# A change to a kernel

A Trainium2 kernel in Tile for eight cores. Each change is traced through the code before it is run; then its result is given, and at the end why.

## The inputs

From the reference program:

~~~python
D_MODEL = 2048
BATCH = 1
SEQ = 512
DEPTH = 1
GRID_W = 64
CTX_LEN = 256
D_MIX = D_MODEL
D_S5 = D_MIX // 2
D_CONV = D_MIX - D_S5
S5_GROUP = 16
S5_GROUPS = D_S5 // S5_GROUP
S5_STATE = 64
N_DIR = 2
CONV_WIDTH = 3
D_IN = 2 * D_S5 + 4 * D_CONV
DEEPNORM_ALPHA = (2.0 * DEPTH) ** 0.25
DEEPNORM_BETA = (8.0 * DEPTH) ** -0.25
LN_EPS = 1e-6
DT_MIN = 1e-3
DT_MAX = 1e-1
kernel_name = 'hybrid_s5_shortconv_deepnorm_dit'
_drawn_inputs = setup_float32
def setup_float32(seed: int = 0) -> dict:
    key = jax.random.key(0)
    ks = jax.random.split(key, 24)
    f32 = jnp.float32
    def nrm(k, shape, s):
        return s * jax.random.normal(k, shape, f32)
    s5_a = (DEPTH, N_DIR, S5_GROUPS, S5_STATE)
    s5_b = (DEPTH, N_DIR, S5_GROUPS, S5_STATE, S5_GROUP)
    s5_c = (DEPTH, N_DIR, S5_GROUPS, S5_GROUP, S5_STATE)
    n_idx = jnp.arange(S5_STATE, dtype=f32)
    return {
        'x': nrm(ks[0], (BATCH, SEQ, D_MODEL), 1.0),
        'c': nrm(ks[1], (BATCH, D_MODEL), 1.0),
        'ctx': nrm(ks[2], (BATCH, CTX_LEN, D_MODEL), 1.0),
        'c_ctx': nrm(ks[3], (D_MODEL,), 1.0),
        'w_ada': nrm(ks[4], (DEPTH, D_MODEL, 3 * D_MODEL), 0.5 * D_MODEL ** -0.5),
        'b_ada': nrm(ks[5], (DEPTH, 3 * D_MODEL), 0.02),
        'w_in': nrm(ks[6], (DEPTH, D_MODEL, D_IN), D_MODEL ** -0.5),
        's5_a_re': -0.5 + nrm(ks[7], s5_a, 0.01),
        's5_a_im': math.pi * n_idx + nrm(ks[8], s5_a, 0.01),
        's5_log_dt': jax.random.uniform(ks[9], (DEPTH, N_DIR, S5_GROUPS), f32,
                                        math.log(DT_MIN), math.log(DT_MAX)),
        's5_b_re': nrm(ks[10], s5_b, (2 * S5_GROUP) ** -0.5),
        's5_b_im': nrm(ks[11], s5_b, (2 * S5_GROUP) ** -0.5),
        's5_c_re': nrm(ks[12], s5_c, S5_STATE ** -0.5),
        's5_c_im': nrm(ks[13], s5_c, S5_STATE ** -0.5),
        's5_d': nrm(ks[14], (DEPTH, D_S5), 1.0),
        'w_glu': nrm(ks[15], (DEPTH, D_S5, D_S5), D_S5 ** -0.5),
        'b_glu': nrm(ks[16], (DEPTH, D_S5), 0.02),
        'conv_w': nrm(ks[17], (DEPTH, CONV_WIDTH, D_CONV), CONV_WIDTH ** -0.5),
        'conv_b': nrm(ks[18], (DEPTH, D_CONV), 0.02),
        'w_out': nrm(ks[19], (DEPTH, D_MIX, D_MODEL), DEEPNORM_BETA * D_MIX ** -0.5),
        'ln_g': 1.0 + nrm(ks[20], (DEPTH, D_MODEL), 0.02),
        'ln_b': nrm(ks[21], (DEPTH, D_MODEL), 0.02),
    }
def setup_float32(seed=0):
    import zlib
    import numpy as np
    out = dict(_drawn_inputs(seed))
    spreads = {}
    factors = {'ctx': 64.0,
     'c_ctx': 64.0,
     'b_ada': 6.986,
     's5_a_re': 64.0,
     's5_a_im': 64.0,
     's5_log_dt': 64.0,
     's5_b_re': 64.0,
     's5_b_im': 64.0,
     's5_c_re': 64.0,
     's5_c_im': 64.0,
     'w_glu': 6.407,
     'b_glu': 64.0,
     'conv_b': 32.255,
     'ln_g': 8.265,
     'ln_b': 7.949}
    for name, (base, spread) in spreads.items():
        noise = np.random.default_rng([zlib.crc32(name.encode()), seed]).standard_normal(out[name].shape)
        drawn = base * np.exp(spread * noise) if base else spread * noise
        out[name] = __import__('jax').numpy.asarray(drawn.astype(out[name].dtype))
    for name, factor in factors.items():
        out[name] = (out[name] * factor).astype(out[name].dtype)
    return out
def setup_inputs():
    return {k: jnp.asarray(v).astype(jnp.bfloat16) for k, v in setup_float32(0).items()}
~~~

## The kernel

This version passes the check below.

~~~python
import math
from concourse import mybir
import concourse.bass as bass
from concourse.masks import make_identity
from concourse.libnrt import (
    PhysicalAddress,
    get_dma_mask_from_physical,
    logical_to_physical_core_id,
)
from concourse.kernels.custom_comms.operand import DstId, remote_transfer
BF = mybir.dt.bfloat16
F32 = mybir.dt.float32
ALU = mybir.AluOpType
AF = mybir.ActivationFunctionType
AX = mybir.AxisListType
GROUPS = [list(range(8))]
ALPHA = 2.0 ** 0.25
EPS = 1e-6
MAGIC = 12582912.0
TWO_PI = 6.2831850
SH8 = ("core_a", "core_b", "hbm")
def input_shard_spec():
    return {
        "ctx": (None, SH8, None),
        "s5_a_re": (None, None, SH8, None),
        "s5_a_im": (None, None, SH8, None),
        "s5_log_dt": (None, None, SH8),
        "s5_b_re": (None, None, SH8, None, None),
        "s5_b_im": (None, None, SH8, None, None),
        "s5_c_re": (None, None, SH8, None, None),
        "s5_c_im": (None, None, SH8, None, None),
        "s5_d": (None, SH8),
        "w_glu": (None, None, SH8),
        "b_glu": (None, SH8),
        "conv_w": (None, None, SH8),
        "conv_b": (None, SH8),
        "w_out": (None, None, SH8),
        "ln_g": (None, SH8),
        "ln_b": (None, SH8),
    }
def kernel(tc, ins, outs):
    nc = tc.nc
    with (
        nc.allow_low_precision(reason="bf16 activations"),
        nc.allow_non_contiguous_dma(reason="parameter layouts"),
        tc.sbuf_pool(name="sb", bufs=1) as sb,
        tc.psum_pool(name="pm", bufs=2) as pm,
        tc.psum_pool(name="pb", bufs=1) as pb,
    ):
        _body(tc, nc, ins, outs[0], sb, pm, pb)
def _sync_dep(tc, later, earlier, why):
    tc.add_manual_dep(
        later.ins,
        earlier.ins.name,
        mybir.DependencyInfo(mybir.DependencyClass.Sync, mybir.DependencyReason.DATA),
        reason=why,
    )
def _body(tc, nc, ins, out, sb, pm, pb):
    def st(shape, dt, name, tag=None):
        return sb.tile(shape, dt, name=name, tag=tag or name)
    xg = [st([128, 8, 4, 96], BF, f"xg{i}") for i in range(4)]
    mall = st([128, 8, 4, 2], F32, "mall")
    Gall = st([128, 8, 512], BF, "Gall")
    Ocv = [st([128, 8, 256], BF, f"Ocv{i}") for i in range(2)]
    Os5 = [st([128, 8, 256], BF, f"Os5{i}") for i in range(2)]
    vall = [st([128, 8, 6], F32, f"vall{i}") for i in range(4)]
    shared = [t[:] for t in (*xg, mall, Gall, *Ocv, *Os5, *vall)]
    E = mybir.EngineType
    with (
        tc.collective(replica_groups=GROUPS, shared_outs=shared, sems=20) as cc,
        tc.manual_schedule(engines={E.PE, E.Activation, E.DVE, E.Pool, E.SP}),
    ):
        _inner(tc, nc, ins, out, sb, pm, pb, st, cc, xg, mall, Gall, Ocv, Os5, vall)
def _inner(tc, nc, ins, out, sb, pm, pb, st, cc, xg, mall, Gall, Ocv, Os5, vall):
    V, S, G, T = nc.vector, nc.scalar, nc.gpsimd, nc.tensor
    free = list(cc.sems)
    oall = [t[:].rearrange("p r k n -> p (r k n)")[:, 0:2048].rearrange("p (r c) -> p r c", r=8) for t in xg]
    HALVES = (slice(0, 8), slice(8, 16))
    NP = 9
    def bank(tag, shape, dt, name):
        return pb.tile(shape, dt, name=name, tag=tag)
    def tt(eng, out_, a, b, op):
        return eng.tensor_tensor(out_, a, b, op)
    def allgather(dst, src, pattern):
        recv = free.pop(0)
        inc = cc.remote_dma_broadcast_einops(dst, src, remote_sem=recv, repeat=pattern)
        trig = cc.triggers[-1]
        cc.wait_inc(recv, inc, acquire=[dst])
        return trig
    def send_to_first(parts):
        slots = [free.pop(0) for _ in parts]
        for arm in tc.SwitchCoreId([mybir.EngineType.Pool], n=256):
            first = arm.logical - arm.logical % 8
            def phys(r):
                return logical_to_physical_core_id(first + r, arm.node_id_4, trn_type="TRN2")
            me, rank, dst = arm.pa.phys, arm.logical % 8, phys(0)
            pa = PhysicalAddress.from_phys(dst)
            arrivals = sum(bin(get_dma_mask_from_physical(phys(r), dst)).count("1") for r in range(1, 8))
            for (n, pr), slot in zip(parts, slots):
                if rank != 0:
                    cc.remote_dma_fused([
                        remote_transfer(
                            dst_ids=[DstId(rid=pa.rid, pnc=pa.pnc)],
                            dma_engine_mask=get_dma_mask_from_physical(me, dst),
                            remote_sem=slot.sem, src=oall[n][pr, 0, :], dst=oall[n][pr, rank, :],
                        )
                    ])
                else:
                    cc.wait_inc(slot, arrivals, acquire=[oall[n][pr]])
    xs = st([96, 2048], BF, "xs")
    prow = st([22, 128], BF, "prow")
    ldt = st([8, 2], BF, "ldt")
    rows = st([32, 128], BF, "rows")
    barow = st([4, 128], BF, "barow")
    btr = st([16, 2, 64, 16], BF, "btr")
    cn = st([128, 2, 2, 64], BF, "cn")
    dcol = st([128, 1], BF, "dcol")
    wg = st([128, 8, 128], BF, "wg")
    wa = [st([128, 16, 256], BF, f"wa{s}") for s in range(2)]
    wu = st([128, 16, 128], BF, "w_u")
    wav = ins["w_ada"][0].rearrange("(k p) (s r c) -> p s k r c", p=128, s=3, r=8)
    w_in = ins["w_in"][0].rearrange("(k p) (s r c) -> p s k r c", p=128, s=6, r=8)
    bav = ins["b_ada"][0].rearrange("(s r b p) -> s r b p", s=3, r=8, b=2)
    xr = ins["x"][0].rearrange("(r t) d -> r t d", r=8)
    pid = nc.sync.partition_id()
    nc.scalar.dma_start(out=xs[0:32, :], in_=ins["ctx"][0])
    nc.scalar.dma_start(out=prow[0:8, :], in_=ins["s5_a_re"][0].rearrange("d (a b) p -> (d a) (b p)", b=2))
    nc.scalar.dma_start(out=prow[8:16, :], in_=ins["s5_a_im"][0].rearrange("d (a b) p -> (d a) (b p)", b=2))
    nc.scalar.dma_start(out=rows[0:16, :], in_=ins["c"][0].rearrange("(k p) -> k p", p=128))
    nc.scalar.dma_start(out=rows[16:32, :], in_=ins["c_ctx"][:].rearrange("(k p) -> k p", p=128))
    G.dma_start(out=ldt[:], in_=ins["s5_log_dt"][0].rearrange("d (a b) -> (d a) b", b=2))
    def slab_part(t, s, ks):
        return nc.sync.dma_start(
            out=t[:, ks, :], in_=w_in[:, s, ks, bass.ds(pid, 1), :].rearrange("p k r c -> p k (r c)")
        )
    def ada_part(s, dst, ks):
        return nc.sync.dma_start(
            out=dst[:, ks, :], in_=wav[:, s, ks, bass.ds(pid, 1), :].rearrange("p k r c -> p k (r c)")
        )
    slabs = {"zs": st([128, 16, 128], BF, "w_zs")}
    QUARTERS = [slice(4 * i, 4 * i + 4) for i in range(4)]
    nc.sync.dma_start(out=xs[32:96, :], in_=xr[bass.ds(pid, 1), :, :].rearrange("r t d -> (r t) d"))
    for ks in HALVES:
        ada_part(0, wa[0], ks)
    for s in range(2):
        nc.sync.dma_start(out=barow[2 * s : 2 * s + 2, :], in_=bav[s, bass.ds(pid, 1)].rearrange("r b p -> (r b) p"))
    for ks in HALVES:
        ada_part(1, wa[1], ks)
    slab_part(wu, 0, QUARTERS[0])
    for ri, nm in enumerate(("s5_c_re", "s5_c_im")):
        nc.sync.dma_start(out=cn[:, :, ri, :], in_=ins[nm][0].rearrange("d g h p -> (g h) d p"))
    for ri, nm in enumerate(("s5_b_re", "s5_b_im")):
        nc.sync.dma_start(out=btr[8 * ri : 8 * ri + 8], in_=ins[nm][0].rearrange("d (a b) p h -> (d a) b p h", b=2))
    warm = st([1, 1], F32, "warm")
    ident = st([128, 128], BF, "ident")
    make_identity(nc, ident[:])
    ramp = st([128, 96], F32, "ramp")
    G.iota(ramp[:], pattern=[[1, 96]], base=0, channel_multiplier=0,
           allow_small_or_imprecise_dtypes=True)
    mhalf = st([128, 4], F32, "mhalf")
    G.memset(mhalf[:], -0.5)
    qpi = st([128, 1], F32, "qpi")
    G.memset(qpi[:], 1.5707962)
    epsc = st([128, 1], F32, "epsc")
    G.memset(epsc[:], EPS)
    S.activation(warm[:], mhalf[0:1, 0:1], AF.Exp)
    pidx = st([128, 1], mybir.dt.int32, "pidx")
    G.iota(pidx[:], pattern=[[0, 1]], base=0, channel_multiplier=1)
    G.dma_start(out=dcol[:], in_=ins["s5_d"][0].rearrange("(p o) -> p o", o=1))
    G.dma_start(out=prow[16:19, :], in_=ins["conv_w"][0])
    G.dma_start(out=prow[19:20, :], in_=ins["conv_b"][:])
    G.dma_start(out=prow[20:21, :], in_=ins["b_glu"][:])
    R = st([128, 2, 8, 16, 16], BF, "R")
    Rv = [R[:, ri].rearrange("p (i d a) m h -> p d i a (m h)", i=2, d=2) for ri in range(2)]
    for ri in range(2):
        G.memset(Rv[ri][:, 0, :, :, 128:256], 0.0)
        G.memset(Rv[ri][:, 1, :, :, 0:128], 0.0)
    def uord(ap):
        return ap.rearrange("p (d i a) -> p i d a", d=2, i=2)
    def uview(ap):
        return ap.rearrange("p (i d a) -> p i d a", d=2, i=2)
    ldx = st([8, 2, 64], BF, "ldx")
    scol = st([128, 24], F32, "scol")
    are, aim = scol[:, 0:8], scol[:, 8:16]
    dt_ = st([128, 8], F32, "dt")
    zr = st([128, 8], F32, "zr")
    tau = st([128, 8], F32, "tau")
    rnd = st([128, 8], F32, "rnd")
    tau8 = st([128, 8], F32, "tau8")
    xa = st([128, 2, 8, NP + 1], F32, "xa")
    ya = st([128, 2, 8, NP + 1], F32, "ya")
    ek = st([128, 8, NP], F32, "ek")
    th = st([128, 8], F32, "th")
    sa = st([128, 2, 8, NP + 1], F32, "sa")
    def frac(x, r):
        V.tensor_scalar(r, x, MAGIC, None, ALU.add)
        V.tensor_scalar(r, r, MAGIC, None, ALU.subtract)
        tt(V, x, x, r, ALU.subtract)
    def negfrac(y, x):
        V.tensor_scalar(y, x, MAGIC, None, ALU.add)
        return V.scalar_tensor_tensor(y, y, MAGIC, x, ALU.subtract, ALU.subtract)
    perm = st([96, 96], BF, "perm")
    V.tensor_copy(perm[:, 0:32], ident[0:96, 31::-1])
    V.tensor_copy(perm[:, 32:96], ident[0:96, 95:31:-1])
    hmask = st([128, 16], F32, "hmask")
    V.tensor_reduce(hmask[:], ident[:].rearrange("p (g h) -> p h g", h=16), AX.X, ALU.add)
    V.tensor_scalar(pidx[:], pidx[:], 16, 4, ALU.bitwise_and, ALU.logical_shift_right)
    gmask = st([128, 2], F32, "gmask")
    V.tensor_copy(gmask[:, 1:2], pidx[:])
    V.tensor_scalar(gmask[:, 0:1], gmask[:, 1:2], -1.0, 1.0, ALU.mult, ALU.add)
    V.tensor_copy(ldx[:], ldt[:].unsqueeze(2).to_broadcast([8, 2, 64]))
    pps = bank("b0", [128, 24], BF, "pps")
    T.transpose(pps[:, 16:24], ldx[:].rearrange("a b p -> a (b p)"), ident[0:8, 0:8])
    T.transpose(pps[:, 0:16], prow[0:16, :], ident[0:16, 0:16])
    tps = bank("b2", [128, 32], BF, "tps")
    T.transpose(tps[:], rows[:], ident[0:32, 0:32])
    bst = st([96, 4, 6], F32, "bst")
    bap = bank("b1", [128, 4], BF, "bap")
    T.transpose(bap[:], barow[:], ident[0:4, 0:4])
    def row_stats(i):
        V.bn_stats(bst[:, i, :], xs[:, 512 * i : 512 * (i + 1)])
    cT = st([128, 32], F32, "cT")
    cth = st([128, 32], F32, "cth")
    sT = st([128, 16, 2], BF, "sT")
    for q in range(4):
        row_stats(q)
    mv = st([96, 2], F32, "mv")
    V.bn_aggr(mv[:], bst[:].rearrange("p a s -> p (a s)"))
    rstd = st([96, 1], F32, "rstd")
    V.tensor_scalar(rstd[:], mv[:, 1:2], EPS, None, ALU.add)
    tt(G, rstd[:], rstd[:], mhalf[0:96, 0:1], ALU.pow)
    V.tensor_copy(cT[:], tps[:])
    S.activation(cth[:], cT[:], AF.Tanh, scale=0.5)
    for x in (2, 0, 1):
        V.tensor_copy(uview(scol[:, 8 * x : 8 * x + 8]), uord(pps[:, 8 * x : 8 * x + 8]))
        if x == 2:
            S.activation(dt_[:], scol[:, 16:24], AF.Exp)
    xn = st([96, 2048], BF, "xn")
    nbias = st([96, 1], F32, "nbias")
    V.scalar_tensor_tensor(nbias[:], mv[:, 0:1], -1.0, rstd[:], ALU.mult, ALU.mult)
    V.tensor_scalar(xn[:, 0:1024], xs[:, 0:1024], mv[:, 0:1], rstd[:], ALU.subtract, ALU.mult)
    S.activation(xn[:, 1024:2048], xs[:, 1024:2048], AF.Identity, scale=rstd[:], bias=nbias[:])
    V.scalar_tensor_tensor(cth[:], cth[:], 1.0, cT[:], ALU.add, ALU.mult)
    V.tensor_scalar(sT[:].rearrange("p k w -> p w k"), cth[:].rearrange("p (w k) -> p w k", w=2), 0.5, None, ALU.mult)
    tt(V, zr[:], are, dt_[:], ALU.mult)
    tt(V, ek[:], zr[:].unsqueeze(2).to_broadcast([128, 8, NP]),
       ramp[:, 0:NP].unsqueeze(1).to_broadcast([128, 8, NP]), ALU.mult)
    S.activation(ek[:], ek[:], AF.Exp)
    S.activation(th[:], zr[:], AF.Tanh, scale=0.5)
    V.scalar_tensor_tensor(tau[:], aim, 1.0 / (2.0 * math.pi), dt_[:], ALU.mult, ALU.mult)
    bacol = st([128, 4], F32, "bacol")
    V.tensor_copy(bacol[:], bap[:])
    V.tensor_scalar(bacol[:, 2:4], bacol[:, 2:4], 1.0, None, ALU.add)
    S.activation(warm[:], mhalf[0:1, 0:1], AF.Sin)
    xT = st([128, 16, 96], BF, "xT")
    xtp = [bank(f"b{4 + half}", [128, 8, 96], BF, f"xtp{half}") for half in range(2)]
    mps = [bank(f"b{(3, 2)[b]}", [128, 2, 2], F32, f"mps{b}") for b in range(2)]
    def mods(s, ks):
        for b in range(2):
            for k in range(ks.start, ks.stop):
                T.matmul(mps[b][:, s, :], wa[s][:, k, 128 * b : 128 * b + 128], sT[:, k, :],
                         start=(k == 0), stop=(k == 15))
    for k in range(16):
        if k == 8:
            mods(0, slice(0, 16))
        T.transpose(xtp[k // 8][:, k % 8, :], xn[:, 128 * k : 128 * k + 128], ident[0:96, 0:96])
    V.tensor_copy(xT[:, 0:8, :], xtp[0][:])
    frac(tau[:], rnd[:])
    V.tensor_scalar(tau8[:], tau[:], 8.0, None, ALU.mult)
    frac(tau8[:], rnd[:])
    S.copy(xT[:, 8:16, :], xtp[1][:])
    def share_tokens(i):
        return allgather(xg[i][:].rearrange("p r k n -> p r (k n)"),
                         xT[:, 4 * i : 4 * i + 4, :].rearrange("p k n -> p (k n)"), "R p c -> S p R c")
    trig = [share_tokens(0)]
    xr2 = st([128, 8, 96], F32, "xr2")
    yr = st([128, 8, 96], F32, "yr")
    tt(G, xr2[:], tau8[:].unsqueeze(2).to_broadcast([128, 8, 96]),
       ramp[:].unsqueeze(1).to_broadcast([128, 8, 96]), ALU.mult)
    G.tensor_scalar(yr[:], xr2[:], MAGIC, None, ALU.add)
    for ks in HALVES:
        mods(1, ks)
    tt(V, xa[:, 0, :, 0:NP], tau[:].unsqueeze(2).to_broadcast([128, 8, NP]),
       ramp[:, 0:NP].unsqueeze(1).to_broadcast([128, 8, NP]), ALU.mult)
    V.tensor_scalar(xa[:, 0, :, NP], tau[:], 0.5, None, ALU.mult)
    V.tensor_scalar(xa[:, 1], xa[:, 0], 0.25, None, ALU.add)
    mloc = st([128, 4, 2], F32, "mloc")
    for b in range(2):
        tt(V, mloc[:].rearrange("p (s b) w -> p b s w", b=2)[:, b], mps[b][:],
           bacol[:].rearrange("p (s b) -> p b s", b=2)[:, b].unsqueeze(2).to_broadcast([128, 2, 2]), ALU.add)
    angles_done = negfrac(ya[:], xa[:])
    _sync_dep(tc, slab_part(wu, 0, QUARTERS[1]), angles_done, "leave room for the exchanges")
    S.activation(sa[:], ya[:], AF.Sin, scale=-TWO_PI)
    cz = st([128, 2, 2, 128], BF, "cz")
    cps = bank("b0", [128, 2, 2, 128], BF, "cps")
    cpad = st([128, 2, 2, 4, 2, 16], BF, "cpad")
    cpf = cpad[:].rearrange("p d r a b h -> p d r (a b h)")
    rot = st([128, 2, 8, 96], BF, "rot")
    dec = st([128, 8, 96], F32, "dec")
    allgather(mall[:], mloc[:], "R p b w -> S p R b w")
    trig.append(share_tokens(1))
    P = st([128, 2, 8, NP], F32, "P")
    tt(V, P[:, 0], ek[:], sa[:, 1, :, 0:NP], ALU.mult)
    powers_done = tt(V, P[:, 1], ek[:], sa[:, 0, :, 0:NP], ALU.mult)
    for q in (2, 3):
        _sync_dep(tc, slab_part(wu, 0, QUARTERS[q]), powers_done, "leave room for the exchanges")
    PW = st([128, 2, 2, 8, 8], BF, "PW")
    Pv = P[:].rearrange("p r (i d a) k -> p d (r i) a k", i=2, d=2)
    PX = [st([128, 16, 8, 16], BF, f"PX{i}") for i in range(2)]
    def order_powers(wv, lo, hi):
        o = PW[:, wv].rearrange("p r (i d a) k -> p d (r i) a k", i=2, d=2)
        V.tensor_copy(o[:, 0], Pv[:, 0, :, :, lo])
        V.tensor_copy(o[:, 1], Pv[:, 1, :, :, hi])
    def widen_powers(wv):
        G.tensor_copy(PX[wv][:].rearrange("p u k h -> p (u k) h"),
                      PW[:, wv].rearrange("p r u k -> p (r u k)").unsqueeze(2).to_broadcast([128, 128, 16]))
    V.tensor_scalar(hmask[:], hmask[:], dcol[:], None, ALU.mult)
    order_powers(0, slice(7, None, -1), slice(0, 8))
    order_powers(1, slice(1, 9), slice(8, 0, -1))
    s2 = sa[:, 0, :, NP]
    xi_ = P[:, 1, :, 1]
    x1, x2, x3, xr_, q1, q2, q3, q4, y1, y2, den = (st([128, 8], F32, f"fx{i}")[:] for i in range(11))
    F = st([128, 2, 8], F32, "F")
    chain = [
        lambda: V.scalar_tensor_tensor(x1, s2, 2.0, s2, ALU.mult, ALU.mult),
        lambda: V.scalar_tensor_tensor(x2, ek[:, :, 1], 1.0, th[:], ALU.add, ALU.mult),
        lambda: tt(V, y1, are, are, ALU.mult),
        lambda: tt(V, y2, aim, aim, ALU.mult),
        lambda: V.tensor_scalar(x3, x1, -1.0, 1.0, ALU.mult, ALU.add),
        lambda: tt(V, q2, xi_, aim, ALU.mult),
        lambda: tt(V, y1, y1, y2, ALU.add),
        lambda: tt(V, x3, x3, x2, ALU.mult),
        lambda: tt(V, q4, xi_, are, ALU.mult),
        lambda: V.reciprocal(den, y1),
        lambda: tt(V, xr_, x3, x1, ALU.subtract),
        lambda: tt(V, q1, xr_, are, ALU.mult),
        lambda: tt(V, q3, xr_, aim, ALU.mult),
        lambda: tt(V, q1, q1, q2, ALU.add),
        lambda: tt(V, q3, q4, q3, ALU.subtract),
        lambda: tt(V, F[:, 0], q1, den, ALU.mult),
        lambda: tt(V, F[:, 1], q3, den, ALU.mult),
    ]
    c3 = st([128, 3, 8, 16], BF, "c3")
    c3v = c3[:].rearrange("p r (i d a) h -> p r d i a h", i=2, d=2)
    cpv = cpad[:].rearrange("p d r (i a) b h -> p d r i a b h", i=2)
    SPLIT = [("VVVS", "SGSV")] * 3 + [("VVVV", "SGSG")]
    def modulate(i):
        for k in range(4 * i, 4 * i + 4):
            r_, kk, m = k // 2, k % 2, k % 4
            for w, (ts, eng) in enumerate(((slice(32, 96), SPLIT[i][0][m]), (slice(0, 32), SPLIT[i][1][m]))):
                ap, sc, sh = xg[i][:, :, m, ts], mall[:, r_, 2 + kk, w : w + 1], mall[:, r_, kk, w : w + 1]
                if eng == "S":
                    S.activation(ap, ap, AF.Identity, scale=sc, bias=sh)
                else:
                    (V if eng == "V" else G).tensor_scalar(ap, ap, sc, sh, ALU.mult, ALU.add)
    ups = [bank(f"b{4 + i}", [128, 4, 12, 8], F32, f"ups{i}") for i in range(2)]
    def u_proj(i):
        for k in range(4 * i, 4 * i + 4):
            for q in range(2):
                T.matmul(ups[q][:].rearrange("p r j t -> p r (j t)"), wu[:, k, :],
                         xg[i][:, 4 * q : 4 * q + 4, k % 4, :], start=(k == 0), stop=(k == 15))
    btp = bank("b1", [128, 16, 16], BF, "btp")
    btf = btr[:].rearrange("r b p h -> r (b p) h")
    for h in range(16):
        T.transpose(btp[:, h, :], btf[:, :, h], ident[0:16, 0:16])
    for b in range(2):
        S.activation(cz[:, :, :, 64 * b : 64 * b + 64], cn[:], AF.Copy, scale=gmask[:, b : b + 1])
    for d in range(2):
        for ri in range(2):
            T.transpose(cps[:, d, ri, :], cz[:, d, ri, :], ident[:])
    S.copy(dec[:], ek[:, :, 8:9].to_broadcast([128, 8, 96]))
    for step in chain[:7]:
        step()
    modulate(0)
    trig.append(share_tokens(2))
    widen_powers(0)
    S.copy(cpf[:, :, 0, :], cps[:, :, 0, :])
    S.activation(cpf[:, :, 1, :], cps[:, :, 1, :], AF.Copy, scale=-1.0)
    bt = st([128, 2, 8, 16], F32, "bt")
    bto = bt[:].rearrange("p r (i d a) h -> p r d i a h", i=2, d=2)
    bti = btp[:].rearrange("p h (r d i a) -> p r d i a h", r=2, d=2, i=2)
    for ri in range(2):
        for d in range(2):
            S.copy(bto[:, ri, d], bti[:, ri, d])
    for step in chain[7:]:
        step()
    u_proj(0)
    modulate(1)
    widen_powers(1)
    trig.append(share_tokens(3))
    u_proj(1)
    V.scalar_tensor_tensor(yr[:], yr[:], MAGIC, xr2[:], ALU.subtract, ALU.subtract)
    Bb = st([128, 3, 8, 16], BF, "Bb")
    t1 = st([128, 2, 8, 16], F32, "t1", "pc")
    t2 = st([128, 2, 8, 16], F32, "t2", "ps")
    tt(V, t1[:], F[:].unsqueeze(3).to_broadcast([128, 2, 8, 16]), bt[:], ALU.mult)
    tt(V, t2[:, 0], F[:, 0].unsqueeze(2).to_broadcast([128, 8, 16]), bt[:, 1], ALU.mult)
    tt(V, t2[:, 1], F[:, 1].unsqueeze(2).to_broadcast([128, 8, 16]), bt[:, 0], ALU.mult)
    inflight = [trig[-2]] * 3
    def paced(d):
        _sync_dep(tc, d, inflight[-3], "leave room for the exchanges")
        inflight.append(d)
    def load_slab(nm, s):
        slabs[nm] = st([128, 16, 128], BF, "w_" + nm, {"bg": "xn", "zc": "xs"}.get(nm))
        for ks in HALVES:
            paced(slab_part(slabs[nm], s, ks))
    for ks in (QUARTERS[0], slice(4, 16)):
        paced(slab_part(slabs["zs"], 1, ks))
    load_slab("v", 2)
    load_slab("cg", 4)
    load_slab("zc", 5)
    load_slab("bg", 3)
    paced(nc.sync.dma_start(out=wg[:], in_=ins["w_glu"][0].rearrange("(k p) n -> p k n", p=128)))
    wgate = st([128, 16, 256], BF, "wgate", "wa0")
    bgate = st([128, 2], BF, "bgate")
    wov = ins["w_out"][0].rearrange("(k p) n -> p k n", p=128)
    xres = st([128, 4, 256], BF, "xres")
    paced(nc.sync.dma_start(
        out=xres[:],
        in_=ins["x"][0].rearrange("(n p) (r c) -> p n r c", p=128, r=8)[:, :, bass.ds(pid, 1), :].rearrange("p n r c -> p n (r c)"),
    ))
    for ks in HALVES:
        paced(ada_part(2, wgate, ks))
    paced(nc.sync.dma_start(out=bgate[:], in_=bav[2, bass.ds(pid, 1)].rearrange("r b p -> p (r b)")))
    lng = st([128, 256], BF, "lng")
    lnb = st([128, 256], BF, "lnb")
    wo = st([128, 16, 256], BF, "wo", "R")
    S.activation(rot[:, 0], yr[:], AF.Sin, scale=-TWO_PI)
    modulate(2)
    S.activation(xr2[:], yr[:], AF.Abs)
    def widen(t3, j):
        return t3[:, j : j + 2].rearrange("p r u h -> p (r u) h").unsqueeze(2).to_broadcast([128, 16, 8, 16])
    w1 = st([128, 2, 8, 128], BF, "w1")
    w2 = st([128, 2, 8, 128], BF, "w2")
    def w4(t):
        return t[:].rearrange("p r u (k h) -> p (r u) k h", h=16)
    v1 = st([128, 2, 8, 128], BF, "v1")
    def v_half(j):
        tt(G, v1[:, j].rearrange("p u (k h) -> p u k h", h=16), PX[1][:, 8 * j : 8 * j + 8],
           c3[:, j].unsqueeze(2).to_broadcast([128, 8, 8, 16]), ALU.mult)
    for j in range(3):
        for d in range(2):
            tt(G, c3v[:, j, d], cpv[:, d, j % 2, :, :, 0], cpv[:, d, j % 2, :, :, 1], ALU.add)
    tt(V, Bb[:, 0], t1[:, 0], t1[:, 1], ALU.subtract)
    tt(V, Bb[:, 1], t2[:, 0], t2[:, 1], ALU.add)
    V.tensor_copy(Bb[:, 2], Bb[:, 0])
    tt(V, w4(w1), PX[0][:], widen(Bb, 0), ALU.mult)
    modulate(3)
    S.activation(rot[:, 1], xr2[:], AF.Sin, scale=-TWO_PI, bias=qpi[:])
    tt(V, w4(w2), PX[0][:], widen(Bb, 1), ALU.mult)
    for ri, (w_, op) in enumerate(((w1, ALU.subtract), (w2, ALU.add))):
        wv = [w_[:, j].rearrange("p (i d a) n -> p d i a n", i=2, d=2) for j in range(2)]
        tt(V, Rv[ri][:, 0, :, :, 0:128], wv[0][:, 0], wv[1][:, 0], op)
        tt(V, Rv[ri][:, 1, :, :, 128:256], wv[0][:, 1], wv[1][:, 1], op)
    WT = st([128, 2, 8, 128], BF, "WT")
    K4 = bank("b0", [128, 240], F32, "K4")
    kb = st([128, 15, 16], BF, "kb")
    VP = st([128, 2, 8, 128], BF, "VP", "PX0")
    v2 = st([128, 2, 8, 128], BF, "v2")
    for j in range(2):
        v_half(j)
    tt(G, VP[:, 0], v1[:, 0], v1[:, 1], ALU.add)
    tt(G, w4(v2), PX[1][:], widen(c3, 1), ALU.mult)
    tt(G, VP[:, 1], v2[:, 0], v2[:, 1], ALU.subtract)
    def w_tables():
        for ri in range(2):
            wtp = bank(f"b{2 + ri}", [128, 8, 128], BF, f"wtp{ri}")
            for u in range(8):
                base = 8 * ((u // 2) % 2)
                T.transpose(wtp[:, u, :], R[:, ri, u, base : base + 8, :].rearrange("p m h -> p (m h)"), ident[:])
            (V.tensor_copy if ri == 0 else S.copy)(WT[:, ri], wtp[:])
    M = st([128, 8, 8, 16], BF, "M")
    def m_kernels():
        for gp in range(4):
            first = True
            for d in range(2):
                u = (gp // 2) * 4 + d * 2 + gp % 2
                for ri in range(2):
                    T.matmul(
                        K4[32 * gp : 32 * gp + 32, :],
                        cpad[:, d, ri, gp].rearrange("p b h -> p (b h)"),
                        R[:, ri, u].rearrange("p m h -> p (m h)")[:, 16 * d : 16 * d + 240],
                        start=first, stop=(d == 1 and ri == 1),
                        tile_position=(0, 32 * gp),
                    )
                    first = False
        S.copy(kb[:].rearrange("p m h -> p (m h)"), K4[:])
        tt(V, kb[:, 7, :], K4[:, 112:128], hmask[:], ALU.add)
    mtp = bank("b1", [128, 8, 128], BF, "mtp")
    def m_transposes():
        for t_ in range(8):
            T.transpose(mtp[:, t_, :], kb[:, 7 - t_ : 15 - t_, :].rearrange("p m h -> p (m h)"), ident[:])
    def m_tables():
        S.copy(M[:].rearrange("p g t h -> p t g h"), mtp[:].rearrange("p t (g h) -> p t g h", h=16))
    class Projection:
        def __init__(self, name):
            self.w, self.k = slabs[name], 0
            self.ps = pm.tile([128, 512], F32, name=name + "ps", tag="mm")
        def run(self, n):
            for k in range(self.k, self.k + n):
                T.matmul(self.ps[:].rearrange("p (r n) -> p r n", r=8), self.w[:, k, :],
                         xg[k // 4][:, :, k % 4, 32:96], start=(k == 0), stop=(k == 15))
            self.k += n
            return self.ps
    def gate_parts(ps, name):
        t_ = st([128, 512], BF, name + "_t")
        S.activation(t_[:], ps[:], AF.Tanh, scale=0.5)
        z_ = st([128, 512], BF, name + "_z", "gate_z")
        S.copy(z_[:], ps[:])
        return t_, z_
    def gate_join(t_, z_, name):
        V.scalar_tensor_tensor(t_[:], t_[:], 1.0, z_[:], ALU.add, ALU.mult)
        return t_
    zsp = Projection("zs")
    u_proj(2)
    pp3 = bank("b0", [128, 22], BF, "pp3")
    T.transpose(pp3[:], prow[:], ident[0:22, 0:22])
    pcol = st([128, 5], F32, "pcol")
    u_proj(3)
    V.memset(dec[:, :, 0:1], 0.0)
    ut = st([128, 96, 8], BF, "ut")
    for q in range(2):
        S.copy(ut[:, 32 + 32 * q : 64 + 32 * q, :].rearrange("p (r j) t -> p r j t", r=4), ups[q][:, :, 4:12, :])
        S.copy(ut[:, 16 * q : 16 * q + 16, :].rearrange("p (r j) t -> p r j t", r=4), ups[q][:, :, 0:4, :])
    S.activation(warm[:], mhalf[0:1, 0:1], AF.Gelu_apprx_tanh)
    zsp.run(4)
    us = st([96, 8, 8, 16], BF, "us")
    usp = [bank(f"b{4 + q}", [96, 4, 128], BF, f"usp{q}") for q in range(2)]
    for q in range(2):
        for t_ in range(4):
            T.transpose(usp[q][:, t_, :], ut[:, :, 4 * q + t_], ident[:])
        eng = V.tensor_copy if q == 0 else S.copy
        eng(us[:, :, 4 * q : 4 * q + 4, :].rearrange("j g t h -> j t g h"),
            usp[q][:].rearrange("j t (g h) -> j t g h", h=16))
    w_tables()
    V.tensor_copy(pcol[:], pp3[:, 16:21])
    hbglu = st([128, 1], F32, "hbglu")
    V.tensor_scalar(hbglu[:], pcol[:, 4:5], 0.5, None, ALU.mult)
    zsp.run(4)
    uc = st([128, 2, 2, 4, 96], BF, "uc")
    for i in range(2):
        for d in range(2):
            utp = bank(f"b{4 - 2 * i + d}", [128, 4, 96], BF, f"utp{i}{d}")
            for g in range(4):
                T.transpose(utp[:, g, :], us[:, 4 * i + g].rearrange("j t h -> j (t h)"),
                            ident[0:96, 0:96] if d == 0 else perm[:])
            (V.tensor_copy if d == 0 else S.copy)(uc[:, i, d], utp[:])
    Gy = st([64, 2, 8, 4, 16], BF, "Gy")
    Gc = st([128, 64, 8], BF, "Gc")
    Gcf = Gc[:].rearrange("p j t -> p (j t)")
    wins, full = slice(31, 95), slice(0, 96)
    wsb = [st([128, 2, 2, 2, 96], BF, f"wsb{i}") for i in range(2)]
    hs = [st([128, 2, 4, 64], BF, f"hs{i}") for i in range(2)]
    def chunk_inputs(i):
        for d in range(2):
            wps = bank(f"b{4 - 2 * i + d}", [128, 2, 2, 96], F32, f"wps{i}{d}")
            for ri in range(2):
                for a in range(2):
                    for b in range(2):
                        T.matmul(
                            wps[64 * b : 64 * b + 64, ri, a, :],
                            WT[:, ri, 4 * i + 2 * d + a, 64 * b : 64 * b + 64],
                            uc[:, i, d, 2 * a + b, :],
                            start=True, stop=True,
                        )
            (V.tensor_copy if (i, d) == (0, 0) else S.copy)(wsb[i][:, :, d], wps[:])
    def states(i):
        us_ = slice(4 * i, 4 * i + 4)
        wf = wsb[i][:].rearrange("p r d a j -> p r (d a) j")
        def rb(ri, w):
            return rot[:, ri, us_, w].unsqueeze(1).to_broadcast([128, 2, 4, w.stop - w.start])
        qc = st([128, 2, 4, 96], BF, f"qc{i}", "qc")
        qs = st([128, 2, 4, 96], BF, f"qs{i}", "qs")
        tt(V, qc[:], wf, rb(1, full), ALU.mult)
        tt(V, qs[:], wf, rb(0, full), ALU.mult)
        gi = st([128, 2, 4, 96], BF, f"gi{i}", "gi")
        tt(V, gi[:, 0], qc[:, 0], qs[:, 1], ALU.add)
        tt(V, gi[:, 1], qc[:, 1], qs[:, 0], ALU.subtract)
        go = st([128, 2, 4, 96], BF, f"go{i}")
        for ri in range(2):
            V.tensor_tensor_scan(
                go[:, ri].rearrange("p a j -> p (a j)"),
                dec[:, us_].rearrange("p a j -> p (a j)"),
                gi[:, ri].rearrange("p a j -> p (a j)"),
                0.0, ALU.mult, ALU.add,
            )
        pc = st([128, 2, 4, 64], BF, f"pc{i}", "pc")
        ps_ = st([128, 2, 4, 64], BF, f"ps{i}", "ps")
        tt(V, pc[:], go[:, :, :, wins], rb(1, wins), ALU.mult)
        tt(V, ps_[:], go[:, :, :, wins], rb(0, wins), ALU.mult)
        for d in range(2):
            u2 = slice(2 * d, 2 * d + 2)
            jj = slice(None) if d == 0 else slice(None, None, -1)
            tt(V, hs[i][:, 0, u2, jj], pc[:, 0, u2], ps_[:, 1, u2], ALU.subtract)
            tt(V, hs[i][:, 1, u2, jj], ps_[:, 0, u2], pc[:, 1, u2], ALU.add)
    def outputs(i):
        yps = [bank(f"b{4 + b}", [64, 2, 128], F32, f"yps{i}{b}") for b in range(2)]
        for a in range(2):
            for b in range(2):
                g = 2 * a + b
                T.matmul(yps[b][:, a, :], uc[:, i, 0, g, 32:96], M[:, 4 * i + g].rearrange("p t h -> p (t h)"),
                         start=(a == 0), stop=False, skip_group_check=True)
        for a in range(2):
            for d in range(2):
                for ri in range(2):
                    for b in range(2):
                        pb_ = slice(64 * b, 64 * b + 64)
                        T.matmul(yps[b][:, a, :], hs[i][pb_, ri, 2 * d + a, :], VP[pb_, ri, 4 * i + 2 * d + a, :],
                                 start=False, stop=(d == 1 and ri == 1), skip_group_check=True)
        for b in range(2):
            S.activation(
                Gy[:, i].rearrange("j t (a b) h -> j b a t h", b=2)[:, b],
                yps[b][:].rearrange("j a (t h) -> j a t h", h=16),
                AF.Gelu_apprx_tanh,
            )
    def gather_g(i):
        gtp = bank("b0", [128, 8, 64], BF, f"gtp{i}")
        pr = slice(64 * i, 64 * i + 64)
        for t_ in range(8):
            T.transpose(gtp[pr, t_, :], Gy[:, i, t_].rearrange("j g h -> j (g h)"), ident[0:64, 0:64])
        S.copy(Gc[pr].rearrange("p j t -> p t j"), gtp[pr])
        allgather(Gall[pr], Gcf[pr], "R p n -> S p R n")
    m_kernels()
    zsp.run(3)
    chunk_inputs(0)
    m_transposes()
    chunk_inputs(1)
    zsp.run(5)
    m_tables()
    states(0)
    zs_t, zs_z = gate_parts(zsp.ps, "zs")
    vpj = Projection("v")
    vpj.run(16)
    vsb = st([128, 512], F32, "vsb", "btr")
    S.copy(vsb[:], vpj.ps[:])
    cgp = Projection("cg")
    cgp.run(4)
    outputs(0)
    cgp.run(6)
    gather_g(0)
    inflight += [cc.triggers[-1]] * 3
    for ks in HALVES:
        paced(nc.sync.dma_start(out=wo[:, ks], in_=wov[:, ks]))
    cgp.run(2)
    states(1)
    zs2 = gate_join(zs_t, zs_z, "zs")
    outputs(1)
    cgp.run(4)
    sv = st([128, 512], F32, "sv")
    tt(V, sv[:], cgp.ps[:], vsb[:], ALU.mult)
    gps = bank("b1", [128, 2], F32, "gps")
    gsum = st([128, 2], F32, "gsum")
    gcol = st([128, 2], BF, "gcol")
    gtps = bank("b4", [128, 2, 128], F32, "gtps")
    gbc = st([128, 256], BF, "gbc")
    wog = st([128, 16, 256], BF, "wog", "wa1")
    def gate_columns():
        for b in range(2):
            for k in range(16):
                T.matmul(gps[:, b : b + 1], wgate[:, k, 128 * b : 128 * b + 128], sT[:, k, 0:1],
                         start=(k == 0), stop=(k == 15))
        tt(V, gsum[:], gps[:], bgate[:], ALU.add)
        V.tensor_scalar(gcol[:], gsum[:], 1.0 / ALPHA, None, ALU.mult)
    def gate_rows():
        for b in range(2):
            T.matmul(gtps[:, b, :], gcol[:, b : b + 1].to_broadcast([128, 128]), ident[:], start=True, stop=True)
        S.copy(gbc[:], gtps[:].rearrange("p b n -> p (b n)"))
    def fold_gate(ks):
        tt(V, wog[:, ks], wo[:, ks], gbc[:].unsqueeze(1).to_broadcast([128, 8, 256]), ALU.mult)
    gate_columns()
    gather_g(1)
    inflight += [cc.triggers[-1]] * 3
    paced(nc.sync.dma_start(out=lng[:], in_=ins["ln_g"][0].partition_broadcast(128)))
    paced(nc.sync.dma_start(out=lnb[:], in_=ins["ln_b"][0].partition_broadcast(128)))
    cvt = st([128, 512], F32, "cvt", "xT")
    V.tensor_scalar(cvt[:], sv[:], pcol[:, 1:2], pcol[:, 3:4], ALU.mult, ALU.add)
    s3 = sv[:].rearrange("p (r c) -> p r c", c=64)
    cv3 = cvt[:].rearrange("p (r c) -> p r c", c=64)
    V.scalar_tensor_tensor(cv3[:, :, 1:64], s3[:, :, 0:63], pcol[:, 0:1], cv3[:, :, 1:64], ALU.mult, ALU.add)
    V.scalar_tensor_tensor(cv3[:, :, 0:63], s3[:, :, 1:64], pcol[:, 2:3], cv3[:, :, 0:63], ALU.mult, ALU.add)
    zpj = Projection("zc")
    zpj.run(2)
    gate_rows()
    zpj.run(14)
    gz = st([128, 512], BF, "gz")
    V.scalar_tensor_tensor(gz[:], zs2[:], 0.25, Gcf, ALU.mult, ALU.mult)
    fold_gate(HALVES[0])
    zc2 = gate_join(*gate_parts(zpj.ps, "zc"), "zc")
    cb = st([128, 512], F32, "cb", "btr")
    V.scalar_tensor_tensor(cb[:], cvt[:], 0.5, zc2[:], ALU.mult, ALU.mult)
    sg = st([128, 512], BF, "sg")
    os5 = st([128, 512], BF, "os5")
    ocv = st([128, 512], BF, "ocv")
    def conv_gate(hf):
        ts = slice(256 * hf, 256 * hf + 256)
        ps = pm.tile([128, 256], F32, name=f"bgps{hf}", tag="mm")
        for k in range(16):
            T.matmul(ps[:].rearrange("p (r n) -> p r n", r=4), slabs["bg"][:, k, :],
                     xg[k // 4][:, 4 * hf : 4 * hf + 4, k % 4, 32:96], start=(k == 0), stop=(k == 15))
        tt(V, ocv[:, ts], ps[:], cb[:, ts], ALU.mult)
        allgather(Ocv[hf][:], ocv[:, ts], "R p n -> S p R n")
    def glu(hf):
        ts = slice(256 * hf, 256 * hf + 256)
        glp = bank(f"b{2 + hf}", [128, 256], F32, f"glp{hf}")
        for r in range(8):
            T.matmul(glp[:], wg[:, r, :], Gall[:, r, ts], start=(r == 0), stop=(r == 7))
        S.activation(sg[:, ts], glp[:], AF.Tanh, scale=0.5, bias=hbglu[:])
        V.scalar_tensor_tensor(os5[:, ts], sg[:, ts], 1.0, gz[:, ts], ALU.add, ALU.mult)
        allgather(Os5[hf][:], os5[:, ts], "R p n -> S p R n")
    conv_gate(0)
    glu(0)
    fold_gate(HALVES[1])
    glu(1)
    S.activation(warm[:], epsc[0:1, :], AF.Sqrt)
    lnga = st([128, 256], F32, "lnga")
    S.mul(lnga[:], lng[:], ALPHA)
    conv_gate(1)
    ops = [bank(f"b{i}", [128, 256], F32, f"ops{i}") for i in (1, 5, 2, 3)]
    vst = st([128, 4, 6], F32, "vst")
    def project_out(n, src, k0, last):
        for r in range(8):
            T.matmul(ops[n][:], src[n // 2][:, r, 128 * (n % 2) : 128 * (n % 2) + 128],
                     wog[:, k0 + r, :], start=False, stop=last and r == 7)
    for n in range(4):
        T.matmul(ops[n][:], ident[:], xres[:, n], start=True, stop=False)
    for n in range(4):
        project_out(n, Os5, 0, False)
        project_out(n, Ocv, 8, True)
    mv2 = st([128, 4, 2], F32, "mv2")
    rs2 = st([128, 4], F32, "rs2")
    vv = st([128, 4, 256], F32, "vv", "w1")
    def stats(n):
        V.bn_stats(vst[:, n, :], ops[n][:])
        allgather(vall[n][:], vst[:, n, :], "R p s -> S p R s")
    def scale_of(n):
        V.bn_aggr(mv2[:, n, :], vall[n][:].rearrange("p r s -> p (r s)"))
        S.activation(rs2[:, n : n + 1], mv2[:, n, 1:2], AF.Sqrt, scale=ALPHA * ALPHA, bias=epsc[:])
    def center(n):
        V.scalar_tensor_tensor(vv[:, n], ops[n][:], mv2[:, n, 0:1], lnga[:], ALU.subtract, ALU.mult)
    def finish(n):
        V.reciprocal(rs2[:, n : n + 1], rs2[:, n : n + 1])
        V.scalar_tensor_tensor(oall[n][:, 0, :], vv[:, n], rs2[:, n : n + 1], lnb[:], ALU.mult, ALU.add)
    whole = slice(0, 128)
    parts = [[(0, whole)], [(1, whole)], [(2, whole)], [(3, slice(0, 64)), (3, slice(64, 128))]]
    stats(0)
    for n in range(4):
        scale_of(n)
        if n == 2:
            stats(3)
        center(n)
        if n < 2:
            stats(n + 1)
        finish(n)
        send_to_first(parts[n])
    with tc.If(pid == 0):
        for n, pr in sum(parts, []):
            nc.sync.dma_start(
                out=out[0, 128 * n + pr.start : 128 * n + pr.stop, :].rearrange("t (r c) -> t r c", r=8),
                in_=oall[n][pr],
            )
~~~

## The check

Each version is built for the chip and then run in the instruction-level simulator with its race detector on. The run must end, and the outputs must be finite and agree with the reference within bounds. A version can fail by a data race, a semaphore race, a deadlock, NaN or inf, wrong values, a read of memory that it has not written, or a refusal by the build. The simulator fills memory that was never written with NaN and refuses most reads of bytes that still belong to an earlier tile. Tile gives a tile its slot at its first write; tiles of one tag take their slots in the order in which the code first writes them, while other ready work may be reordered; a deadlock over slots is found when the kernel is built.

## Change 1, to the kernel above

~~~diff
--- before.py
+++ after.py
@@ -681,13 +681,9 @@
     zpj = Projection("zc")
     zpj.run(2)
     gate_rows()
-    zpj.run(14)
     gz = st([128, 512], BF, "gz")
     V.scalar_tensor_tensor(gz[:], zs2[:], 0.25, Gcf, ALU.mult, ALU.mult)
     fold_gate(HALVES[0])
-    zc2 = gate_join(*gate_parts(zpj.ps, "zc"), "zc")
-    cb = st([128, 512], F32, "cb", "btr")
-    V.scalar_tensor_tensor(cb[:], cvt[:], 0.5, zc2[:], ALU.mult, ALU.mult)
     sg = st([128, 512], BF, "sg")
     os5 = st([128, 512], BF, "os5")
     ocv = st([128, 512], BF, "ocv")
@@ -705,27 +701,31 @@
         for r in range(8):
             T.matmul(glp[:], wg[:, r, :], Gall[:, r, ts], start=(r == 0), stop=(r == 7))
         S.activation(sg[:, ts], glp[:], AF.Tanh, scale=0.5, bias=hbglu[:])
+    def gate_s5(hf):
+        ts = slice(256 * hf, 256 * hf + 256)
         V.scalar_tensor_tensor(os5[:, ts], sg[:, ts], 1.0, gz[:, ts], ALU.add, ALU.mult)
         allgather(Os5[hf][:], os5[:, ts], "R p n -> S p R n")
+    zpj.run(10)
+    glu(0)
+    gate_s5(0)
+    zpj.run(4)
+    fold_gate(HALVES[1])
+    zc2 = gate_join(*gate_parts(zpj.ps, "zc"), "zc")
+    cb = st([128, 512], F32, "cb", "btr")
+    V.scalar_tensor_tensor(cb[:], cvt[:], 0.5, zc2[:], ALU.mult, ALU.mult)
     conv_gate(0)
-    glu(0)
-    fold_gate(HALVES[1])
-    glu(1)
-    S.activation(warm[:], epsc[0:1, :], AF.Sqrt)
     lnga = st([128, 256], F32, "lnga")
     S.mul(lnga[:], lng[:], ALPHA)
     conv_gate(1)
     ops = [bank(f"b{i}", [128, 256], F32, f"ops{i}") for i in (1, 5, 2, 3)]
     vst = st([128, 4, 6], F32, "vst")
-    def project_out(n, src, k0, last):
-        for r in range(8):
-            T.matmul(ops[n][:], src[n // 2][:, r, 128 * (n % 2) : 128 * (n % 2) + 128],
-                     wog[:, k0 + r, :], start=False, stop=last and r == 7)
-    for n in range(4):
+    def project_out(n, order):
         T.matmul(ops[n][:], ident[:], xres[:, n], start=True, stop=False)
-    for n in range(4):
-        project_out(n, Os5, 0, False)
-        project_out(n, Ocv, 8, True)
+        for j, (src, k0) in enumerate(order):
+            for r in range(8):
+                T.matmul(ops[n][:], src[n // 2][:, r, 128 * (n % 2) : 128 * (n % 2) + 128],
+                         wog[:, k0 + r, :], start=False, stop=(j == 1 and r == 7))
+    s5_cv, cv_s5 = ((Os5, 0), (Ocv, 8)), ((Ocv, 8), (Os5, 0))
     mv2 = st([128, 4, 2], F32, "mv2")
     rs2 = st([128, 4], F32, "rs2")
     vv = st([128, 4, 256], F32, "vv", "w1")
@@ -734,24 +734,47 @@
         allgather(vall[n][:], vst[:, n, :], "R p s -> S p R s")
     def scale_of(n):
         V.bn_aggr(mv2[:, n, :], vall[n][:].rearrange("p r s -> p (r s)"))
-        S.activation(rs2[:, n : n + 1], mv2[:, n, 1:2], AF.Sqrt, scale=ALPHA * ALPHA, bias=epsc[:])
+        rs = rs2[:, n : n + 1]
+        if n == 0:
+            V.tensor_scalar(rs, mv2[:, n, 1:2], ALPHA * ALPHA, EPS, ALU.mult, ALU.add)
+            tt(G, rs, rs, mhalf[:, 0:1], ALU.pow)
+        else:
+            S.activation(rs, mv2[:, n, 1:2], AF.Sqrt, scale=ALPHA * ALPHA, bias=epsc[:])
     def center(n):
         V.scalar_tensor_tensor(vv[:, n], ops[n][:], mv2[:, n, 0:1], lnga[:], ALU.subtract, ALU.mult)
     def finish(n):
-        V.reciprocal(rs2[:, n : n + 1], rs2[:, n : n + 1])
+        if n > 0:
+            V.reciprocal(rs2[:, n : n + 1], rs2[:, n : n + 1])
         V.scalar_tensor_tensor(oall[n][:, 0, :], vv[:, n], rs2[:, n : n + 1], lnb[:], ALU.mult, ALU.add)
     whole = slice(0, 128)
     parts = [[(0, whole)], [(1, whole)], [(2, whole)], [(3, slice(0, 64)), (3, slice(64, 128))]]
+    project_out(0, s5_cv)
+    glu(1)
+    S.activation(warm[:], epsc[0:1, :], AF.Sqrt)
+    project_out(1, s5_cv)
     stats(0)
-    for n in range(4):
-        scale_of(n)
-        if n == 2:
-            stats(3)
-        center(n)
-        if n < 2:
-            stats(n + 1)
-        finish(n)
-        send_to_first(parts[n])
+    gate_s5(1)
+    project_out(2, cv_s5)
+    project_out(3, cv_s5)
+    scale_of(0)
+    center(0)
+    finish(0)
+    stats(1)
+    send_to_first(parts[0])
+    scale_of(1)
+    center(1)
+    finish(1)
+    stats(2)
+    send_to_first(parts[1])
+    scale_of(2)
+    center(2)
+    stats(3)
+    finish(2)
+    send_to_first(parts[2])
+    scale_of(3)
+    center(3)
+    finish(3)
+    send_to_first(parts[3])
     with tc.If(pid == 0):
         for n, pr in sum(parts, []):
             nc.sync.dma_start(
~~~

### Trace

1. Hunks in order.
 - Hunk 1 removes `zpj.run(14)`, and the `zc2` and `cb` lines, from their old place. It touches tags "mm", "gate_z" and "btr".
 - Hunk 2 splits `glu` into `glu` and `gate_s5`. It places `zpj.run(10)`, `glu(0)`, `gate_s5(0)`, `zpj.run(4)`, `fold_gate(HALVES[1])`, `zc2`, `cb`, then `conv_gate(0)`; `glu(1)` and the Sqrt warm-up leave this place. `project_out(n, order)` now carries its own identity matmul. Banks b1, b5, b2, b3.
 - Hunk 3 gives token block 0 a Pool `pow` in place of Sqrt and reciprocal, interleaves `project_out`, `glu(1)`, `stats(0)`, `gate_s5(1)`, and unrolls the final loop. It touches `rs2`, `vall`, `oall` (a view of `xg`) and the order of `free.pop(0)`.

2. Does the zc projection still cover k = 0..15? `zpj.run(2)` gives 0, 1; `zpj.run(10)` gives 2..11; `zpj.run(4)` gives 12..15. `start=(k == 0)` and `stop=(k == 15)` each fire once. `glu(0)` runs inside this open group but writes `glp0` in b2, while `zcps` sits in pool `pm`. The Trainium skill's PSUM page limits a `first_mm` clear to its own 2 KiB bank and the quadrants written, so `glp0`'s start does not clear the bits of `zcps`.

3. Are "mm" slots free in order? There are two: zs A, v B, cg A, zc B, bg0 A, bg1 B. bg0 needs `cgps` read, which `tt(V, sv[:], cgp.ps[:], vsb[:], ALU.mult)` does earlier. bg1 needs `zcps` read, and `gate_parts(zpj.ps, "zc")` stands before `conv_gate(0)`. No cycle arises.

4. Is `cb` written before use, and is its slot free? `cb` has tag "btr", last held by `vsb`, whose reader is the `sv` line above. `cb` is bound and written before `conv_gate(0)`, whose body reads `cb[:, ts]`. Both tiles are 2048 bytes per partition.

5. Is `gate_s5` complete as a closure? It sets its own `ts` and reads `sg`, `gz`, `os5`. `gz` is written after `gate_rows()`. `sg[:, 0:256]` comes from `glu(0)` just before, and `sg[:, 256:512]` from `glu(1)`, before `gate_s5(1)`. Both halves of `os5` are written before being sent.

6. Banks. `ops` tiles are obtained for b1, b5, b2, b3 before `glu(1)` obtains `glp1` in b3. Does the call order put `ops3` ahead of `glp1`? A slot is given at first write. `glp1` is written in `glu(1)`, and `ops[3]` in `project_out(3, cv_s5)`, later on the same PE stream. So b3 goes `wps11`, `glp1`, `ops3`, and `ops3` waits for the Tanh read of `glp1`. The PE work which that Tanh needs precedes `ops3`. No slot cycle here.

7. Accumulation in `project_out`. For n = 0: identity matmul with `start=True`, then j = 0 over Os5 with `wog[:, 0..7]`, j = 1 over Ocv with `wog[:, 8..15]`, stop at j = 1, r = 7. For n = 2, Ocv with k0 = 8 goes first, then Os5 with k0 = 0. The weight pairing is kept and only fp32 sum order changes. `src[n // 2]` is index 0 for n = 0, 1 and index 1 for n = 2, 3. Each group owns its bank.

8. Is `wog` whole before `project_out(0)`? `fold_gate(HALVES[0])` follows `gz`; `fold_gate(HALVES[1])` precedes `conv_gate(0)`. Both halves are written.

9. Does the new order deadlock within a core? PE: conv 0, conv 1, out 0, glu 1, out 1, out 2, out 3. Out 0 and out 1 need only Os5[0] and Ocv[0], both sent before. Out 2 needs Ocv[1], sent in `conv_gate(1)`, and Os5[1], sent by `gate_s5(1)`. On DVE, `gate_s5(1)` follows `stats(0)`, whose `bn_stats` needs out 0 only. `glu(1)` on PE follows out 0. So nothing before `gate_s5(1)` needs Os5[1].

10. Does it deadlock between cores? The engine carrying `cc.wait_inc` is not printed; take the worst case, a Pool queue that waits in code order. Pool then meets s5_0, cv_0, cv_1, vall 0, s5_1, the `pow`, vall 1, send 0, and so on. Each send precedes its own wait and depends only on earlier waits. On rank 0 the wait for parts[0] is met by sends other ranks issue at the same code position, which need vall[1], already sent by rank 0. The same holds for parts[1], after `stats(2)`, and for parts[2], after `stats(3)`. No cycle.

11. Semaphores: 20 are asked for. Counts: xg 4, mall 1, Gall 2, Ocv 2, Os5 2, vall 4, parts 1+1+1+2 = 5; total 20. Each is popped once, in identical order on every core, so no wait shares a semaphore with another exchange.

12. Remote overwrite of rank 0's `xg`. `oall[n]` aliases `xg[n]`; the last readers are the matmuls of `conv_gate(1)`. Another rank sends parts[0] only after `finish(0)`, which needs `vall[0]` from every rank. Rank 0's contribution follows `bn_stats` of `ops[0]`, filled by out 0, which stands behind `conv_gate(1)` on PE. Does issue order suffice? The TensorE page states that matmuls start and complete in program order, so the completion of out 0 covers those reads. Parts 1..3 come later still. On rank 0, `finish(n)` writes column block 0 and remote ranks write blocks 1..7, which are disjoint.

13. Block 0's scale. `V.tensor_scalar(rs, mv2[:, n, 1:2], ALPHA * ALPHA, EPS, ALU.mult, ALU.add)` gives α²·var + eps; `pow` with `mhalf` = -0.5 gives the reciprocal root. `finish(0)` skips the reciprocal, so the value agrees with Sqrt followed by reciprocal. Operands are fp32 SBUF columns [128, 1], with `mhalf` filled by memset over 128 partitions. No PSUM operand reaches Pool. The handoff DVE to Pool to DVE on `rs2` is seen through the tile accesses. For n = 1..3, Sqrt and reciprocal remain paired.

14. Does Pool's `pow` close a loop with DVE? DVE `finish(0)` waits for it; Pool needs, among others, vall 0 and s5_1 before it, whose DVE sources `stats(0)` and `gate_s5(1)` precede `finish(0)`. Closed by the code order.

15. Final statistics. `stats(1)` follows `finish(0)`, `stats(2)` follows `finish(1)`, `stats(3)` precedes `finish(2)`; each stands before its `scale_of`. Each `center(n)` precedes its `finish(n)`. `lnga` is written before `conv_gate(1)`. PE writes of `ops2` and `ops3` overlap only reads in b1 and b5, so no bank is shared.

16. Weighing. No data, slot or order fault was met. The riskiest new access is `glp1` in b3 while `ops3` is already named for b3, closed by first-write slotting and the place of `project_out(3, cv_s5)` after `glu(1)`. Next is the remote write into `xg`, closed by `project_out(0, s5_cv)` standing after `conv_gate(1)`. The engine of the exchange waits is unseen, which leaves some doubt. The forecast is a pass.

Verdict before the run: it passes the check (chance of passing: 83 in 100).

### Result

The version passed the check.

## Why change 1 passed

A near version read memory that it had not written, or went out of bounds:

~~~text
concourse.bass_interp.WorkerFailure: Worker process crashed during simulation: 1 (exit code 1), 3 (exit code 1), 4 (exit code 1), 5 (exit code 1), 6 (exit code 1)
Worker 1 raised RuntimeError: Attempt to read data for sbuf tensor Os51_112 (id: 15) accessed memory that's uninitialized
(The other workers' errors are in this exception's `raised`, and on stderr.)
~~~

From that version to this one:

~~~diff
--- before.py
+++ after.py
@@ -753,8 +753,8 @@
     S.activation(warm[:], epsc[0:1, :], AF.Sqrt)
     project_out(1, s5_cv)
+    stats(0)
+    gate_s5(1)
     project_out(2, cv_s5)
     project_out(3, cv_s5)
-    stats(0)
-    gate_s5(1)
     scale_of(0)
     center(0)
~~~

The easiest place to break is the first read of `Os5[1]`. `project_out(2, cv_s5)` and `project_out(3, cv_s5)` reach it through `src[n // 2]`, and peers fill it only by the exchange in `gate_s5(1)`.

The deciding rule is settled from the tools' source: `cc.wait_inc` executes nothing by default. It makes this core's later reads and writes of the acquired buffer wait for the count, not its earlier ones. So `cc.wait_inc(recv, inc, acquire=[dst])` must be written before the reading matmuls. Here `gate_s5(1)` stands ahead of `project_out(2, cv_s5)`, so both projections wait. `project_out(0, s5_cv)` and `project_out(1, s5_cv)` use only index 0, whose exchange comes earlier in `gate_s5(0)`.

The near version wrote `gate_s5(1)` after both projections. Their reads came before the declaration, so nothing held them. The message names `Os51_112` as uninitialized, which is `Os5[1]`. It names no instruction; the reader is likely in `project_out(2, cv_s5)`, the first on the PE stream to use that buffer. Moving `stats(0)` along with it does not explain an unwritten `Os51`, since that call fills `vall[0]`. Whether the near order would give wrong numbers on a chip is not run.

The trace in hindsight. The forecast was right. Step 9 comes nearest: it places "Os5[1], sent by gate_s5(1)" ahead of out 2, but uses that against deadlock and never asks whether the acquire is declared before the read. Step 16 ranks b3 and the write into `xg` instead.

Step 15 is false in "overlap only reads in b1 and b5": the identity and `Ocv` matmuls of `ops2` need nothing from `glu(1)`, so the Tanh read of `glp1` in b3 can overlap them. The banks still differ.

Step 10 reasons from a worst case, "a Pool queue that waits in code order", that does not arise here: a default `wait_inc` holds no engine. That closes the doubt left in step 16. The 20 semaphores of step 11 recount correctly.

To carry over. When a change reorders an exchange and the matmuls that read its destination, check that the default `wait_inc` acquiring that buffer is written before every such read, because only later accesses wait.
